# A change to a kernel

A Trainium2 kernel in raw Bass. Each change is traced through the code before it is run; then its result is given, and at the end why.

## The inputs

From the reference program:

~~~python
D_MODEL = 2048
BATCH = 1
SEQ = 256
DEPTH = 1
SSM_EXPAND = 2
D_INNER = SSM_EXPAND * D_MODEL
SSM_HEAD_DIM = 64
SSM_HEADS = D_INNER // SSM_HEAD_DIM
SSM_GROUPS = 8
SSM_STATE = 128
SSM_CONV = 4
SSM_CHUNK = 128
SSM_GN = SSM_GROUPS * SSM_STATE
SSM_CONV_DIM = D_INNER + 2 * SSM_GN
ATTN_HEADS = 32
ATTN_KV_HEADS = 4
ATTN_HEAD_DIM = 64
ATTN_GROUP = ATTN_HEADS // ATTN_KV_HEADS
ATTN_WIDTH = ATTN_HEADS * ATTN_HEAD_DIM
KV_WIDTH = ATTN_KV_HEADS * ATTN_HEAD_DIM
WINDOW = 128
N_BRANCH = 2
D_FF = 5632
FFN_CONV = 3
NORM_EPS = 1e-5
IN_SPLITS = (D_INNER, D_INNER + SSM_CONV_DIM, D_INNER + SSM_CONV_DIM + SSM_HEADS,
             D_INNER + SSM_CONV_DIM + SSM_HEADS + ATTN_WIDTH,
             D_INNER + SSM_CONV_DIM + SSM_HEADS + ATTN_WIDTH + KV_WIDTH,
             D_INNER + SSM_CONV_DIM + SSM_HEADS + ATTN_WIDTH + 2 * KV_WIDTH)
IN_PROJ_DIM = D_INNER + SSM_CONV_DIM + SSM_HEADS + ATTN_WIDTH + 2 * KV_WIDTH + N_BRANCH * D_MODEL
def setup_inputs(seed: int = 0) -> dict:
    key = jax.random.key(seed)
    ks = jax.random.split(key, 20)
    f32 = jnp.float32
    L = DEPTH
    def nrm(k, shape, scale):
        return jax.random.normal(k, shape, f32) * scale
    dt0 = jnp.exp(jax.random.uniform(ks[5], (L, SSM_HEADS), f32, np.log(1e-3), np.log(1e-1)))
    dt_bias = dt0 + jnp.log(-jnp.expm1(-dt0))
    return {
        'x': nrm(ks[0], (BATCH, SEQ, D_MODEL), 1.0),
        'attn_norm_w': 1.0 + nrm(ks[1], (L, D_MODEL), 0.02),
        'w_in': nrm(ks[2], (L, D_MODEL, IN_PROJ_DIM), D_MODEL ** -0.5),
        'ssm_conv_w': nrm(ks[3], (L, SSM_CONV, SSM_CONV_DIM), SSM_CONV ** -0.5),
        'ssm_conv_b': nrm(ks[4], (L, SSM_CONV_DIM), 0.02),
        'dt_bias': dt_bias,
        'a_log': jnp.log(jax.random.uniform(ks[6], (L, SSM_HEADS), f32, 1.0, 16.0)),
        'd_skip': 1.0 + nrm(ks[7], (L, SSM_HEADS), 0.02),
        'ssm_norm_w': 1.0 + nrm(ks[8], (L, D_INNER), 0.02),
        'attn_sinks': nrm(ks[9], (L, ATTN_HEADS), 0.5),
        'w_ssm_out': nrm(ks[10], (L, D_INNER, D_MODEL), D_INNER ** -0.5),
        'w_attn_out': nrm(ks[11], (L, ATTN_WIDTH, D_MODEL), ATTN_WIDTH ** -0.5),
        'w_o': nrm(ks[12], (L, D_MODEL, D_MODEL), D_MODEL ** -0.5),
        'ffn_norm_w': 1.0 + nrm(ks[13], (L, D_MODEL), 0.02),
        'w_ffn_in': nrm(ks[14], (L, D_MODEL, 2 * D_FF), D_MODEL ** -0.5),
        'ffn_conv_w': nrm(ks[15], (L, FFN_CONV, D_FF), FFN_CONV ** -0.5),
        'ffn_conv_b': nrm(ks[16], (L, D_FF), 0.02),
        'w_ffn_out': nrm(ks[17], (L, D_FF, D_MODEL), D_FF ** -0.5),
        'final_norm_w': 1.0 + nrm(ks[18], (D_MODEL,), 0.02),
    }
def setup_inputs(seed=0):
    import zlib
    import numpy as np
    out = dict(_drawn_inputs(seed))
    spreads = {}
    factors = {'attn_norm_w': 3.119,
     'ssm_conv_b': 3.874,
     'd_skip': 64.0,
     'ssm_norm_w': 5.382,
     'attn_sinks': 12.249,
     'ffn_norm_w': 3.886,
     'ffn_conv_b': 5.672,
     'final_norm_w': 8.07}
    for name, (base, spread) in spreads.items():
        noise = np.random.default_rng([zlib.crc32(name.encode()), seed]).standard_normal(out[name].shape)
        drawn = base * np.exp(spread * noise) if base else spread * noise
        out[name] = __import__('jax').numpy.asarray(drawn.astype(out[name].dtype))
    for name, factor in factors.items():
        out[name] = (out[name] * factor).astype(out[name].dtype)
    return out
~~~

## The kernel

This version passes the check below. Parts that the changes do not touch are left out, as marked.

~~~python
from contextlib import ExitStack
import concourse.bass as bass
from concourse import mybir
F32 = mybir.dt.float32
F32R = mybir.dt.float32r
ALU = mybir.AluOpType
ACT = mybir.ActivationFunctionType
AX = mybir.AxisListType
ds = bass.ds
P = 128
SEQ = 256
TT = SEQ // P
# ... lines 13 to 15 left out
SH, HD = 64, 64
G, NS = 8, 128
HG = SH // G
GW = DI // G
# ... lines 20 to 22 left out
TAPS, FTAPS = 4, 3
# ... lines 24 to 28 left out
C_C = C_B + G * NS
C_DT = C_C + G * NS
C_Q = C_DT + SH
C_K = C_Q + AH * HD
C_GS = C_K + 2 * KVH * HD
C_GA = C_GS + D
SLOTS = 4
# ... lines 36 to 41 stand in the diff
U_X, X_UN = U_G + G_UN * G, 16
U_Q, Q_UN = U_X + X_UN, 8
U_M, M_UN, M_IT = U_Q + Q_UN * (KVH - 1), 40, D // W5
U_O = U_M + M_UN * M_IT - 8
U_F, F_UN, F_IT = U_O + 32, 8, FF // W2
U_E, E_UN, E_IT = U_F + F_UN * F_IT, 2 * (FF // P) // 2, 2
# ... lines 48 to 51 left out
J_G = 1
J_X = J_G + 5 * G // 2
# ... lines 54 to 56 left out
H_G = 1
H_X = H_G + 5 * G
# ... lines 59 to 62 left out
for _n, _w in (("attn_norm", KD), ("ffn_norm", KD), ("conv_w", 48 * TAPS), ("conv_b", 48),
# ... lines 64 to 68 left out
def build(nc, x, params, w_in, w_ssm, w_attn, w_o, w_fi, w_fo, fnorm, out):
# ... lines 70 to 73 left out
    with ExitStack() as ctx:
        top = (nc.sbuf_base + 511) // 512 * 512
        end = nc.sbuf_usable_end
        def place(name, shape, at, dt=F32):
# ... lines 78 to 88 left out
        ident, top = place("ident", [P, P], top)
# ... lines 90 to 96 left out
        rt, top = place("rt", [P, SEQ], top)
        region = (top + 511) // 512 * 512
        KB, NA, NSM = 1024, 48, DI // P
# ... lines 100 to 123 left out
        ysum, a = place("ysum", [P, SEQ], a)
# ... lines 125 to 127 left out
        sv, a = place("sv", [P, 6, SEQ], a)
        szb, a = place("szb", [P, 4, SEQ], a)
        xd, a = place("xd", [P, TT, GW], a)
# ... lines 131 to 133 left out
        ysq, a = place("ysq", [P, 4, SEQ], region + 80 * KB)
# ... lines 135 to 142 left out
        dtt, a = place("dtt", [P, 2, TT, SH], a)
# ... lines 144 to 160 left out
        ps = ctx.enter_context(nc.psum_tensor("ps", [P, 8, 512], F32))
        A, B, M = 0, 2, 4
        def sem(name):
            return ctx.enter_context(nc.semaphore(name))
        raw_landed = [sem(f"raw_landed{i}") for i in range(SLOTS)]
        hi_ready, lo_ready, unit_used = sem("hi_ready"), sem("lo_ready"), sem("unit_used")
        pair_free = {A: sem("pair_a_free"), B: sem("pair_b_free")}
        x_landed = [sem(f"x_landed{j}") for j in range(4)]
        h1_landed = [sem(f"h1_landed{t}") for t in range(TT)]
        norm_landed, par_landed, fw_landed = sem("norm_landed"), sem("par_landed"), sem("fw_landed")
        ident_ready, consts_ready, squares_done = sem("ident_ready"), sem("consts_ready"), sem("squares_done")
        mean_ready, rstd_ready = sem("mean_ready"), sem("rstd_ready")
        panel_added, rb_ready, rt_turned = sem("panel_added"), sem("rb_ready"), sem("rt_turned")
        norm_turned, uh_ready, u_ready = sem("norm_turned"), sem("uh_ready"), sem("u_ready")
        dt_abs, dt_exp, dt_done, dt_turned, dtt_ready = (sem("dt_abs"), sem("dt_exp"), sem("dt_done"),
                                                         sem("dt_turned"), sem("dtt_ready"))
        cum_done, acol_ready, cum_stored = sem("cum_done"), sem("acol_ready"), sem("cum_stored")
        k_turned, kdup_ready, k_cur, v_cur = sem("k_turned"), sem("kdup_ready"), sem("k_cur"), sem("v_cur")
        q_scaled = sem("q_scaled")
        scores_done, logits_done, max_ready = sem("scores_done"), sem("logits_done"), sem("max_ready")
        exps_done, probs_ready, probs_turned, pt_ready = (sem("exps_done"), sem("probs_ready"),
                                                          sem("probs_turned"), sem("pt_ready"))
# ... lines 183 to 189 stand in the diff
        ah_ready, al_ready = sem("ah_ready"), sem("al_ready")
        half_kept, cs_ready = sem("second_half_kept"), sem("cs_ready")
        sgs_ready, sga_ready = sem("sgs_ready"), sem("sga_ready")
        merged, m_turned, mh_ready, ml_ready = sem("merged"), sem("m_turned"), sem("mh_ready"), sem("ml_ready")
        gs_ready, fconv_first, fconv_done, gelu_ready = (
            sem("gs_ready"), sem("fconv_first"), sem("fconv_done"), sem("gelu_ready"))
        ht_ready, hh_ready, hl_ready = sem("ht_ready"), sem("hh_ready"), sem("hl_ready")
        tile0_done = sem("tile0_done")
        y_final, out_written = (sem("y_final_vector"), sem("y_final_scalar")), sem("out_written")
        def pcol(name, i=0, n=1):
            return par[:, ds(i + PC[name], n)]
        block = ctx.enter_context(nc.Block())
        @block.sync
        def _(sp):
            def load_x(j):
                for t in range(TT):
                    c = slice(j * W5, (j + 1) * W5)
                    sp.dma_start(x_tok[:, t, c], x_v[t][:, c]).then_inc(x_landed[j], 16)
            def load(s, d, src, kt, w):
                if s >= SLOTS:
                    sp.wait_ge(lo_ready, d + (s - SLOTS + 1))
                dst = raw[:, s % SLOTS, 0:kt * w].rearrange("p (k n) -> p k n", k=kt)
                return sp.dma_start(dst, src)
            def stream(s, d, name, k0, kt, c, w):
                load(s, d, wv[name][:, k0:k0 + kt, ds(c, w)], kt, w).then_inc(raw_landed[s % SLOTS], 16)
# ... lines 215 to 221 left out
            sp.dma_start(par[:, 0:KD], params[:, 0:KD]).then_inc(norm_landed, 16)
# ... lines 223 to 230 left out
            keys(3)
            sp.dma_start(par[:, KD:PW], params[:, KD:PW]).then_inc(par_landed, 16)
            for i in range(4, 8):
                keys(i)
            stream(U_DT, 0, "in", 0, KD, C_DT, SH)
            def group(g, d):
# ... lines 237 to 242 stand in the diff
                columns(U_G + 16, d, "in", g * GW + (C_Z + W2), KD)
            def row_load(g):
                sp.dma_start(rows_b[:].rearrange("p h c n -> p (h c n)"),
                             cum_rows[g:g + 1, :].to_broadcast([P, HG * SEQ])).then_inc(rows_landed, 16)
            group(0, 0)
            sp.wait_ge(acol_ready, 1)
            sp.dma_start(cum_rows.rearrange("g (h n) -> (g h) n", h=HG), act_rows[:]).then_inc(cum_stored, 16)
            group_end(0, 0)
            sp.wait_ge(cum_stored, 16)
# ... lines 252 to 259 stand in the diff
            rows(U_X + 8, 0, "in", C_GS, KD)
            with sp.Fori(1, KVH) as q:
                for j in range(2):
                    columns(U_Q + 4 * j, (q - 1) * Q_UN, "in", q * (2 * W2) + (C_Q + j * W2), KD)
            def merge_block(d, n):
                rows(U_M, d, "ssm", n, DI // P)
                rows(U_M + 16, d, "in", n + C_GA, KD)
                rows(U_M + 24, d, "attn", n, KD)
            with sp.Fori(0, M_IT - 1) as m:
# ... lines 269 to 272 left out
            sp.wait_ge(ml_ready, 4)
            for t in range(TT):
                sp.dma_start(h1[:, t, :], x_v[t]).then_inc(h1_landed[t], 16)
            for j in range(1, 4):
                rows(U_O + 8 * j, 0, "o", j * W5, KD)
            sp.dma_start(fw[:], fnorm.to_broadcast([P, D])).then_inc(fw_landed, 16)
            with sp.Fori(0, F_IT) as f:
# ... lines 280 to 282 left out
            with sp.Fori(0, E_IT) as e:
                for j in range(2):
                    rows(U_E + (KF // 2) * j, e * E_UN, "fo", e * (2 * W5) + j * W5, KF)
            for t in range(TT):
                for j in range(2):
                    sp.wait_ge(y_final[j], t + 1)
                    sp.dma_start(out_v[t][:, OUT_COLS[j]], yw[:, t, OUT_COLS[j]]).then_inc(out_written, 16)
            sp.wait_ge(out_written, 16 * 2 * TT)
        @block.gpsimd
        def _(po):
            po.memset(ident[:], 0.0)
            po.drain()
            po.affine_select(out=ident[:], in_=ident[:], compare_op=ALU.not_equal, fill=1.0,
                             base=0, pattern=[[-1, P]], channel_multiplier=1).then_inc(ident_ready, 1)
            po.memset(neghalf[:], -0.5)
            po.memset(inv_w[:], 1.0 / GW)
            po.memset(masks[:], 1.0)
            po.memset(strict[:], 1.0)
            for h in range(AH):
                po.memset(nslope[:, h:h + 1], -2.0 ** (-8.0 / AH * (h + 1)))
            po.iota(disti[:, 0:P], [[-1, P]], base=0, channel_multiplier=1)
            po.iota(disti[:, P:3 * P], [[-1, 2 * P]], base=P, channel_multiplier=1)
            po.drain()
            for i in (0, 2):
                po.affine_select(out=masks[:, i, :], in_=masks[:, i, :], compare_op=ALU.is_ge, fill=0.0,
                                 base=0, pattern=[[1, P]], channel_multiplier=-1)
            po.affine_select(out=strict[:], in_=strict[:], compare_op=ALU.is_ge, fill=0.0,
                             base=-1, pattern=[[-1, P]], channel_multiplier=1)
            po.tensor_copy(dist[:], disti[:])
            po.drain()
            po.affine_select(out=dist[:, 0:P], in_=dist[:, 0:P], compare_op=ALU.is_ge, fill=BIG,
                             base=0, pattern=[[-1, P]], channel_multiplier=1)
            po.affine_select(out=dist[:, P:3 * P], in_=dist[:, P:3 * P], compare_op=ALU.is_ge, fill=BIG,
                             base=P, pattern=[[-1, 2 * P]], channel_multiplier=1)
            po.drain()
            po.affine_select(out=dist[:, P:3 * P], in_=dist[:, P:3 * P], compare_op=ALU.is_ge, fill=BIG,
                             base=-1, pattern=[[1, 2 * P]], channel_multiplier=-1).then_inc(consts_ready, 1)
            def root(n, t0=0, t1=TT):
                po.wait_ge(mean_ready, n)
                po.tensor_tensor(rstd[:, t0:t1], ssum[:, t0:t1], neghalf[:, t0:t1], ALU.pow).then_inc(rstd_ready, 1)
            root(1)
# ... lines 324 to 331 stand in the diff
                po.tensor_copy(vcur[:], vtok[:, :, ds(h * HD, HD)]).then_inc(v_cur, 1)
            def q_scaled_in(j, pair, n):
                po.wait_ge(pair_free[pair], n)
                q = qT[:, 2 * j:2 * j + 2, :]
                po.tensor_tensor(q, q, rt[:, None, :].to_broadcast([P, 2, SEQ]), ALU.mult).then_inc(q_scaled, 1)
            po.wait_ge(kdup_ready, 1)
            k_static(0)
            v_static(0)
            q_scaled_in(0, A, J_X + 1)
            q_scaled_in(1, B, J_X + 1)
            with po.Fori(1, KVH) as h:
                q_scaled_in(0, B, h + J_Q)
                po.wait_ge(scores_done, h * 4)
                k_static(h)
                q_scaled_in(1, A, h + J_Q)
                po.wait_ge(pv_done, h * 4)
# ... lines 348 to 352 left out
        def _(act):
# ... lines 354 to 361 left out
            def x_squares(t, j):
                for i in range(2):
                    act.wait_ge(x_landed[2 * j + i], 16 * TT)
                act.drain()
# ... lines 366 to 387 left out
            def dt_keep():
                act.wait_ge(unit_used, U_DT + 1)
                act.activation(hb[0:SH, 0], ps[0:SH, M + 1, SEQ:2 * SEQ], ACT.Copy)
                act.activation(hb[0:SH, 1], ps[SH:P, M + 1, 0:SEQ], ACT.Copy).then_inc(half_kept, 1)
# ... lines 392 to 409 left out
            def att_keep(h, i):
                act.wait_ge(pv_done, h * 4 + (i + 1))
                act.activation(acts[:, ds(h * 4 + (NSM + i), 1), :].rearrange("p a n -> p (a n)"),
                               ps[:, M + 3, SEQ:2 * SEQ], ACT.Copy).then_inc(attn_out, 1)
            def att_side(h, u, older=True, newer=True):
                if u == 1 and older:
# ... lines 416 to 418 left out
                if u == 3:
                    if older:
# ... lines 421 to 424 left out
                if u == 5:
                    if older:
# ... lines 427 to 434 left out
            def conv_start(n, tiles):
                act.wait_ge(cs_ready, n)
                for i, (slot, ch) in enumerate(tiles):
                    act.activation(cv[:, slot, :], cs[:, i, :], ACT.Identity,
                                   scale=pcol("conv_w", ch * TAPS + (TAPS - 1)), bias=pcol("conv_b", ch)) \
                        .then_inc(conv_first, 1)
            def silu_conv(k):
                act.wait_ge(conv_done, k * 3 + 3)
                act.activation(sv[:].rearrange("p a n -> p (a n)"), cv[:].rearrange("p a n -> p (a n)"),
                               ACT.Silu).then_inc(sv_ready, 1)
# ... lines 445 to 454 stand in the diff
                act.drain()
                for c in (0, 2):
                    act.activation(dec[:, :, c, :], dec[:, :, c, :], ACT.Exp, scale=-1.0)
            def cross_decays(k):
                for h in range(HG):
                    last = act.activation(dec[:, h, 1, :], rows_b[:, h, 1, :], ACT.Exp,
                                          bias=acol[:, 2, ds(k * HG + h, 1)])
                last.then_inc(decay_ready, 1)
            def rows_done(k):
                act.wait_ge(decay_ready, k + 1)
                act.sem_inc(rows_used, 1)
            def y_squares(k):
                act.wait_ge(y_gated, k + 1)
                act.activation(ysq[:], y[:], ACT.Square).then_inc(y_squared, 1)
            def group(g, odd, it, body):
                def release(q):
                    act.wait_ge(pair_free[(A, B)[(5 * odd + q) % 2]], it * 5 + ((5 * odd + q) // 2 + J_G + 1))
                def second(q, done):
                    release(q - 1)
                    half_keep((A, B)[(5 * odd + q) % 2], done)
                for u in range(G_UN):
                    hi_of(U_G + u, g * G_UN)
                    if u == 2 and not (isinstance(g, int) and g == 0):
                        second(-1, g * G_UN + U_G)
                    if u in (6, 10, 14, 18):
                        second(u // 4 - 1, g * G_UN + (U_G + u // 4 * 4))
                    if u == 7:
                        conv_start(g * 3 + 1, ((4, g + 32), (5, g + 40)))
                    if u == 11:
                        conv_start(g * 3 + 2, ((0, g * 4), (1, g * 4 + 1)))
# ... lines 485 to 506 stand in the diff
                if u == 4:
                    dt_exps()
                if u == 1:
                    act.wait_ge(unit_used, U_DT)
                    act.wait_ge(rb_ready, 1)
# ... lines 512 to 517 left out
                    last.then_inc(pair_free[B], 1)
                if u == 5:
                    act.wait_ge(k_turned, 1)
                    act.activation(kdup[:].rearrange("p (a h) n -> p a (h n)", a=2), ps[:, M + 2:M + 4, :],
                                   ACT.Copy, scale=HD ** -0.5).then_inc(kdup_ready, 1)
                if u == 15:
                    act.wait_ge(cum_done, 1)
# ... lines 525 to 535 stand in the diff
                    act.activation(dst[:, t, :], ps[:, pair + t, :], ACT.Sigmoid,
                                   scale=rstd1[:, t:t + 1]).then_inc(ready, 1)
            for u in range(X_UN):
                hi_of(U_X + u, 0)
                if u == 2:
                    act.wait_ge(pair_free[A], J_X)
                    half_keep(B, U_X)
                if u == 6:
                    act.wait_ge(pair_free[B], J_X)
                    half_keep(A, U_X + 4)
                if u == 10:
                    act.wait_ge(pair_free[A], J_X + 1)
                    half_keep(B, U_X + 8)
                ssd_side(G - 1, u, 13)
            def q_second(h):
                act.wait_ge(pair_free[B], h + J_Q)
                half_keep(A, h * Q_UN + U_Q)
            def q_block(h, body, older=True):
                for u in range(Q_UN):
                    hi_of(U_Q + u, h * Q_UN)
                    if u == 2 and older:
                        q_second(h)
                    if u == 6:
                        act.wait_ge(pair_free[A if older else B], h + J_Q)
                        half_keep(B, h * Q_UN + (U_Q + 4))
                    body(u)
            def first_head(u):
                if u == 3:
                    gate(sgs, A, U_X + X_UN, sgs_ready)
                if u == 7:
                    act.wait_ge(y_kept, G)
                att_side(0, u, older=False)
            q_block(0, first_head, older=False)
# ... lines 569 to 584 left out
            for u in range(M_UN):
# ... lines 586 to 598 left out
                elif u < 14:
                    act.drain()
# ... lines 601 to 621 left out
            def square_panel(n, j):
                act.wait_ge(panel_added, n)
                for t in range(TT):
                    act.drain()
# ... lines 626 to 649 left out
            def h_hi(f):
                act.wait_ge(ht_ready, f + 1)
                act.activation(hH[:, ds(f * 2, 2), :], ht[:], ACT.Copy).then_inc(hh_ready, 1)
            def gate_half(f):
                act.wait_ge(pair_free[B], f + J_OB)
                half_keep(A, f * F_UN + (U_F + 4))
            def value_half(f):
                act.wait_ge(pair_free[A], f + (J_OA + 1))
# ... lines 658 to 685 left out
            half = E_UN // 2
# ... lines 687 to 693 left out
            for t in range(TT):
                act.wait_ge(panel_added, 8 + t)
                act.drain()
# ... lines 697 to 701 left out
        def _(ve):
# ... lines 703 to 706 left out
            def mean(n, t0=0, t1=TT):
                ve.tensor_reduce(ssum[:, t0:t1, None], ss[:, t0:t1, 0:n], op=ALU.add, axis=AX.X)
                ve.drain()
                ve.tensor_scalar(ssum[:, t0:t1], ssum[:, t0:t1], 1.0 / D, EPS, ALU.mult, ALU.add).then_inc(mean_ready, 1)
# ... lines 711 to 718 left out
            ve.sem_inc(pair_free[A], 1)
# ... lines 720 to 726 left out
            def spread(n):
                ve.wait_ge(rstd_ready, n)
                ve.tensor_copy(rb[:], rstd[:, :, None].to_broadcast([P, TT, P])).then_inc(rb_ready, 1)
            def take_rt(n):
                ve.wait_ge(rt_turned, n)
                ve.tensor_copy(rt[:], ps[:, M, 0:SEQ])
                ve.drain()
            def halves(dst, pair, n):
                ve.wait_ge(half_kept, n)
                ve.tensor_tensor(dst, ps[:, pair:pair + 2, 0:SEQ], hb[:], ALU.add).then_inc(pair_free[pair], 1)
            def scaled(dst, pair, n):
                halves(dst, pair, n)
                ve.drain()
                return ve.tensor_tensor(dst, dst, rt[:, None, :].to_broadcast([P, 2, SEQ]), ALU.mult)
# ... lines 741 to 744 left out
            ve.drain()
# ... lines 746 to 750 left out
            def dt_take():
# ... lines 752 to 754 left out
                ve.drain()
                ve.tensor_tensor(W(0), W(0), hb[0:SH, 1], ALU.add)
                ve.drain()
                ve.tensor_tensor(W(0), W(0), rt[0:SH, :], ALU.mult)
                ve.drain()
                ve.tensor_scalar(W(0), W(0), par[0:SH, PC["dt_bias"]:PC["dt_bias"] + 1], None, ALU.add)
                ve.drain()
# ... lines 762 to 764 left out
            def atanh_start():
                ve.wait_ge(dt_exp, 1)
                ve.tensor_scalar(W(3), W(1), 2.0, None, ALU.add)
                ve.drain()
                ve.reciprocal(W(4), W(3))
                ve.drain()
                ve.tensor_tensor(W(3), W(1), W(4), ALU.mult)
                ve.drain()
                ve.tensor_tensor(W(4), W(3), W(3), ALU.mult)
                ve.drain()
                ve.tensor_scalar(W(5), W(4), 1.0 / 17, None, ALU.mult)
                ve.drain()
            def atanh_terms(*ns):
                for n in ns:
                    ve.scalar_tensor_tensor(out=W(5), in0=W(5), scalar=1.0 / n, in1=W(4), op0=ALU.add, op1=ALU.mult)
                    ve.drain()
            def dt_end():
                ve.scalar_tensor_tensor(out=W(5), in0=W(5), scalar=1.0, in1=W(3), op0=ALU.add, op1=ALU.mult)
                ve.drain()
                ve.scalar_tensor_tensor(out=W(0), in0=W(5), scalar=2.0, in1=W(2), op0=ALU.mult, op1=ALU.add)
                ve.drain()
                ve.tensor_scalar(W(6), W(0), dtw[:, 7, 0:1], -1.0, ALU.mult, ALU.mult).then_inc(dt_done, 1)
            ve.wait_ge(consts_ready, 1)
            def dt_side(u):
# ... lines 789 to 799 left out
                if u == 13:
                    ve.wait_ge(dt_turned, 1)
                    ve.tensor_copy(dtt[:].rearrange("p a c n -> p (a c n)"), ps[:, M, 0:2 * TT * SH]).then_inc(dtt_ready, 1)
# ... lines 803 to 809 left out
            def att_logits(h, i):
                S = stat[:, i]
                ve.wait_ge(scores_done, h * 4 + (i + 1))
                for j in range(2):
                    last = ve.scalar_tensor_tensor(out=lg[:, i, j, :], in0=dist[:],
                                                   scalar=nslope[:, ds(h * HK + (2 * i + j), 1)],
                                                   in1=ps[:, M + j, 0:3 * P], op0=ALU.mult, op1=ALU.add)
                last.then_inc(logits_done, 1)
                ve.drain()
                mx = pairs(S[:, 0, :])
                ve.tensor_reduce(mx[:, :, 0:1], lg[:, i, :, 0:P], op=ALU.max, axis=AX.X)
                ve.tensor_reduce(mx[:, :, 1:2], lg[:, i, :, P:3 * P], op=ALU.max, axis=AX.X)
                ve.drain()
                sink = par[:, ds(h * HK + (PC["sinks"] + 2 * i), 2)][:, :, None].to_broadcast([P, 2, 2])
                ve.tensor_tensor(pairs(S[:, 4, :]), mx, sink, ALU.max)
                ve.drain()
                ve.tensor_scalar(S[:, 1, :], S[:, 4, :], -1.0, None, ALU.mult)
                ve.tensor_tensor(pairs(S[:, 2, :]), sink, pairs(S[:, 4, :]), ALU.subtract).then_inc(max_ready, 1)
            def att_probs(h, i):
                S = stat[:, i]
                ve.wait_ge(exps_done, h * 4 + (i + 1))
                ve.tensor_tensor(S[:, 4, :], S[:, 3, :], S[:, 2, :], ALU.add)
                ve.drain()
                ve.reciprocal(S[:, 5, :], S[:, 4, :])
                ve.drain()
                r = pairs(S[:, 5, :])
                ve.tensor_tensor(lg[:, i, :, 0:P], lg[:, i, :, 0:P], r[:, :, 0:1].to_broadcast([P, 2, P]), ALU.mult)
                ve.tensor_tensor(lg[:, i, :, P:3 * P], lg[:, i, :, P:3 * P], r[:, :, 1:2].to_broadcast([P, 2, 2 * P]),
                                 ALU.mult).then_inc(probs_ready, 1)
            def att_first(h, u, older=True):
                if u in (0, 2) and older:
                    att_probs(h - 1, 2 + u // 2)
                if u in (4, 6):
                    att_probs(h, u // 2 - 2)
            def att_side(h, u, older=True):
                if u == 0 and older:
                    att_logits(h - 1, 3)
                if u in (2, 4, 6):
# ... lines 848 to 856 stand in the diff
                                                       scalar=pcol("conv_w", ch * TAPS + tap), in1=cv[:, slot, sh:SEQ],
                                                       op0=ALU.mult, op1=ALU.add)
# ... lines 859 to 892 stand in the diff
                    ve.wait_ge(decay_ready, k + 1)
                d = dec[:, 4 * half:4 * half + 4].rearrange("p h c n -> p h (c n)")
                m = cbm[:].rearrange("p c n -> p (c n)")[:, None, :].to_broadcast([P, 4, 3 * P])
                ve.tensor_tensor(d, d, m, ALU.mult).then_inc(g_ready, 1)
            def ssd_skip(k):
                ve.wait_ge(y_done, k + 1)
                for i in range(4):
                    o = (i % 2) * SEQ
                    last = ve.scalar_tensor_tensor(out=y[:, i, :], in0=sv[:, i, :], scalar=dch[:, ds(k * 4 + i, 1)],
                                                   in1=ps[:, M + 1 + i // 2, o:o + SEQ], op0=ALU.mult, op1=ALU.add)
                last.then_inc(y_skipped, 1)
            def ssd_gate(k):
                ve.wait_ge(sz_ready, k + 1)
# ... lines 906 to 913 stand in the diff
            def ssd_spread(k):
                ve.wait_ge(y_rstd, k + 1)
                ve.tensor_copy(rb[:], rstd[:, :, None].to_broadcast([P, TT, P])).then_inc(y_spread, 1)
            def ssd_scale(k):
                ve.wait_ge(y_rt, k + 1)
                for i in range(4):
                    last = ve.scalar_tensor_tensor(out=acts[:, ds(k * 4 + i, 1), :].rearrange("p a n -> p (a n)"),
# ... lines 921 to 932 stand in the diff
                    ve.drain()
                if u == at["low"]:
                    ssd_blocks(k, 0)
                if u == at["high"]:
                    ssd_blocks(k, 1)
                if u == at["skip"]:
                    ssd_skip(k)
                    ve.drain()
                if u == at["gate"]:
                    ssd_gate(k)
                if u == at["sum"]:
                    ssd_sum(k)
                if u == at["mean"]:
                    ssd_mean(k)
            group(0, 0, 0, dt_side)
            group(1, 1, 0, lambda u: ssd_side(0, u, older=False))
            with ve.Fori(1, G // 2) as it:
# ... lines 950 to 960 stand in the diff
                if u == 10:
                    halves(qT[:, 2:4, :], B, H_X + 2)
            ssd_spread(G - 1)
            def q_first(h, u):
                if u == 6:
                    ve.wait_ge(scores_done, h * 4 + 2)
                    halves(qT[:, 0:2, :], B, h * 2 + (H_Q + 1))
            def q_rest(h, u):
                if u == 2:
                    ve.wait_ge(scores_done, h * 4)
                    halves(qT[:, 2:4, :], A, h * 2 + H_Q)
            def branch_lo(n, dst, src, h):
                ve.wait_ge(ah_ready, n)
                ve.tensor_tensor(dst, src, h.bitcast(F32), ALU.subtract).then_inc(al_ready, 1)
            for u in range(Q_UN):
                att_first(0, u, older=False)
                lo_of(U_Q + u, 0)
                if u == 3:
                    ssd_scale(G - 1)
                q_first(0, u)
                att_side(0, u, older=False)
            with ve.Fori(1, KVH - 1) as h:
                for u in range(Q_UN):
# ... lines 984 to 988 left out
                    if u % 2 == 1:
                        c = ds(h * 16 + (2 * (u - 1) - 16), 4)
                        branch_lo(h * 4 + ((u + 1) // 2 - 4), aL[:, c, :], acts[:, c, :], aHs[:, c, :])
            def merge_ssm(m, d, u):
                if u == 18:
                    ve.wait_ge(unit_used, d + (U_M + 16))
                    ve.wait_ge(sgs_ready, m * TT + TT)
                    ve.tensor_tensor(mraw[:, :, ds(m * W5, W5)], ps[:, B:B + 2, :], sgs[:], ALU.mult) \
                        .then_inc(pair_free[B], 1)
            def merge_attn(m, done):
                ve.wait_ge(unit_used, done)
                ve.wait_ge(sga_ready, m * TT + TT)
                ve.tensor_tensor(sga[:], ps[:, B:B + 2, :], sga[:], ALU.mult).then_inc(pair_free[B], 1)
                ve.drain()
# ... lines 1003 to 1046 left out
            def add_panel(done, pair, j):
                ve.wait_ge(unit_used, done)
                cols = slice(j * W5, (j + 1) * W5)
                ve.tensor_tensor(h1[:, :, cols], h1[:, :, cols], ps[:, pair:pair + 2, :], ALU.add).then_inc(panel_added, 1)
# ... lines 1051 to 1069 left out
            def gate_scaled(f):
                scaled(gs[:], A, f * 2 + (H_F + 1)).then_inc(gs_ready, 1)
            def gate_rest(f):
                ve.wait_ge(fconv_first, f * 2 + 2)
                for tap in range(FTAPS - 1):
# ... lines 1075 to 1079 left out
                    if tap < FTAPS - 2:
                        ve.drain()
                last.then_inc(fconv_done, 1)
            def h_of(f):
                scaled(ht[:], B, f * 2 + (H_F + 2))
                ve.drain()
                ve.wait_ge(gelu_ready, f + 1)
                ve.tensor_tensor(ht[:], ht[:], gv[:], ALU.mult).then_inc(ht_ready, 1)
# ... lines 1088 to 1120 left out
            half = E_UN // 2
# ... lines 1122 to 1131 left out
            for t in range(TT):
# ... lines 1133 to 1136 left out
                ve.tensor_tensor(h1[:, t, cols], h1[:, t, cols], ps[:, B + t, :], ALU.add).then_inc(panel_added, 1)
                ve.drain()
# ... lines 1139 to 1142 left out
                ve.tensor_scalar(yw[:, t, OUT_COLS[0]], yw[:, t, OUT_COLS[0]], rstd[:, t:t + 1], None,
                                 ALU.mult).then_inc(y_final[0], 1)
        @block.tensor
        def _(pe):
# ... lines 1147 to 1183 left out
            def job(pair, n):
                pe.wait_ge(pair_free[pair], n)
# ... lines 1186 to 1228 left out
            def turn_keys():
                pe.wait_ge(pair_free[B], 1)
                for h in range(KVH):
                    for t in range(TT):
                        o = (h % 2) * SEQ + t * P
                        src = ktok[:, t, h].rearrange("p a d -> p (a d)")
# ... lines 1235 to 1259 left out
            def turn_probs(h, i):
# ... lines 1261 to 1263 left out
                else:
                    pe.wait_ge(y_kept, G)
                for j in range(2):
                    for c in range(3):
                        o = (3 * j + c) * P
                        last = pe.transpose(ps[:, M + 2 + o // 512, o % 512:o % 512 + P],
                                            lg[:, i, j, c * P:(c + 1) * P], ident[:])
                last.then_inc(probs_turned, 1)
            def values(h, i):
# ... lines 1273 to 1275 left out
                for j in range(2):
                    r = slice(j * HD, j * HD + HD)
                    p = pT[:, i % 2, j * 3 * P:(j + 1) * 3 * P]
                    pe.matmul(ps[r, M + 3, SEQ:2 * SEQ], vcur[:, 0, :], p[:, 0:SEQ], start=True, stop=False)
                    last = pe.matmul(ps[r, M + 3, SEQ + P:2 * SEQ], vcur[:, 1, :], p[:, SEQ:3 * P], start=False, stop=True)
                last.then_inc(pv_done, 1)
            def att_before(h, u, older=True):
                if u == 0:
                    if older:
                        values(h - 1, 2)
                    scores(h, 0)
                if u == 1 and older:
                    turn_probs(h - 1, 3)
                if u == 2:
                    if older:
# ... lines 1291 to 1295 left out
                    values(h, 0)
                    scores(h, 2)
                if u == 5:
                    turn_probs(h, 1)
                if u == 6:
                    values(h, 1)
# ... lines 1302 to 1317 stand in the diff
                        pe.wait_ge(g_ready, k * 2 + (1 + i // 2))
                    for j in range(2):
                        h, r = 2 * i + j, slice(j * HD, (j + 1) * HD)
                        out, c = ps[r, M + 1 + i // 2, (i % 2) * SEQ:(i % 2 + 1) * SEQ], slice(h * HD, (h + 1) * HD)
                        pe.matmul(out, xd[:, 0, c], dec[:, h, 0:2, :].rearrange("p c n -> p (c n)"), start=True, stop=False)
                        last = pe.matmul(out[:, P:SEQ], xd[:, 1, c], dec[:, h, 2, :], start=False, stop=True)
                last.then_inc(y_done, 1)
            def mean_y(k):
                pe.wait_ge(y_summed, k + 1)
                for t in range(TT):
                    last = pe.matmul(ps[:, M + 3, SEQ + t:SEQ + t + 1], ysum[:, t * P:(t + 1) * P], inv_w[:, 0:1],
                                     start=True, stop=True)
                last.then_inc(y_meaned, 1)
            def turn_root(k):
                pe.wait_ge(y_spread, k + 1)
# ... lines 1333 to 1343 stand in the diff
                    mean_y(k)
            def keys_after(u):
                if u == 1:
                    turn_keys()
                if u == 9:
# ... lines 1349 to 1351 left out
            def group(g, odd, it, after):
                for u in range(G_UN):
                    q = 5 * odd + u // 4
                    pair = (A, B)[q % 2]
                    if u % 4 == 0:
                        job(pair, it * 5 + (q // 2 + J_G))
                    if u < 4:
                        columns(U_G + u, g * G_UN, pair + u // 2, KD, 8 * (u % 2), 8, w=P)
                    else:
                        columns(U_G + u, g * G_UN, pair, KD, 4 * (u % 4), 4)
                    after(u)
            group(0, 0, 0, keys_after)
            pe.wait_ge(kdup_ready, 1)
            pe.wait_ge(acol_ready, 1)
            group(1, 1, 0, lambda u: ssd_after(0, u, older=False))
            with pe.Fori(1, G // 2) as it:
                for odd in range(2):
                    g = it * 2 + odd
                    group(g, odd, it, lambda u: ssd_after(g - 1, u))
# ... lines 1371 to 1481 left out
            half = E_UN // 2
# ... lines 1483 to 1499 left out
def kernel(**inputs):
# ... lines 1501 to 1506 left out
    def heads(v):
        return np.concatenate([v.reshape(SH, 1), np.zeros((P - SH, 1), np.float32)])
# ... lines 1509 to 1525 left out
~~~

## The check

Each version is built for the chip and then run in the instruction-level simulator with its race detector on. The run must end, and the outputs must be finite and agree with the reference within bounds. A version can fail by a data race, a semaphore race, a deadlock, NaN or inf, wrong values, a read of memory that it has not written, or a refusal by the build. The simulator fills memory that was never written with NaN and refuses most reads of bytes that still belong to an earlier tile. The race detector takes semaphore waits and drains, with what follows from them, as order. Queue order serves between TensorE's matmuls and transposes, except in the row-tile case below; on another engine it does not order a compute instruction's write after an earlier compute instruction's read, whatever the distance. It also counts as data races, when nothing orders them, two engines on one PSUM bank and 32-partition quadrant, reads included; two matmuls from different row tiles of one tiling mode into one bank and quadrant; and two Pool instructions in which different Q7 cores both read or both write the same 16 partitions, the cores being counted from each operand's start partition. A wait on an engine's compute instruction covers its earlier compute instructions. Most reads of SBUF or PSUM bytes last written under another tensor's name are refused, padding included.

## Change 1, to the kernel above

~~~diff
--- before.py
+++ after.py
@@ -36,6 +36,7 @@
 SLOT = 1024
 W2 = 256
 W5 = 512
+B32 = 32
 U_KV = 0
 U_DT = U_KV + 8
 U_G, G_UN = U_DT + 1, 20
@@ -183,7 +184,7 @@
         pv_done, attn_out = sem("pv_done"), sem("attn_out")
         sv_ready, z_scaled, rows_landed, rows_used = sem("sv_ready"), sem("z_scaled"), sem("rows_landed"), sem("rows_used")
         conv_first, conv_done, sz_ready = sem("conv_first"), sem("conv_done"), sem("sz_ready")
-        decay_ready, x_turned, g_ready = sem("decay_ready"), sem("x_turned"), sem("g_ready")
+        decay_ready, bc_done, g_ready = sem("decay_ready"), sem("bc_done"), sem("g_ready")
         y_done, y_skipped, y_gated, y_squared = sem("y_done"), sem("y_skipped"), sem("y_gated"), sem("y_squared")
         y_summed, y_meaned, y_mean_ready, y_rstd = sem("y_summed"), sem("y_meaned"), sem("y_mean_ready"), sem("y_rstd")
         y_spread, y_rt, y_kept = sem("y_spread"), sem("y_rt"), sem("y_kept")
@@ -237,6 +238,9 @@
                 for i in range(4):
                     stream(U_G + i, d, "in", 8 * (i % 2), 8, g * NS + (C_B, C_C)[i // 2], P)
                 columns(U_G + 4, d, "in", g * GW + C_X, KD)
+                if g:
+                    sp.wait_ge(rows_used, g)
+                    row_load(g)
                 columns(U_G + 8, d, "in", g * GW + (C_X + W2), KD)
                 columns(U_G + 12, d, "in", g * GW + C_Z, KD)
             def group_end(g, d):
@@ -252,8 +256,6 @@
             row_load(0)
             for g in range(1, G):
                 group(g, g * G_UN)
-                sp.wait_ge(rows_used, g)
-                row_load(g)
                 group_end(g, g * G_UN)
             columns(U_X, 0, "in", C_Q, KD)
             columns(U_X + 4, 0, "in", C_Q + W2, KD)
@@ -324,8 +326,22 @@
             def y_root(k):
                 po.wait_ge(y_mean_ready, k + 1)
                 po.tensor_tensor(rstd[:], ssum[:], neghalf[:], ALU.pow).then_inc(y_rstd, 1)
-            with po.Fori(0, G) as g:
-                y_root(g)
+            def z_scaled_in(odd, it, j):
+                q = 5 * odd + 3 + j
+                po.wait_ge(pair_free[(A, B)[q % 2]], it * 5 + (q // 2 + J_G + 1))
+                z = szb[:, 2 * j:2 * j + 2, :]
+                po.tensor_tensor(z, z, rt[:, None, :].to_broadcast([P, 2, SEQ]), ALU.mult).then_inc(z_scaled, 1)
+            def z_and_root(odd, it, k):
+                z_scaled_in(odd, it, 0)
+                if k is not None:
+                    y_root(k)
+                z_scaled_in(odd, it, 1)
+            z_and_root(0, 0, None)
+            z_and_root(1, 0, 0)
+            with po.Fori(1, G // 2) as it:
+                for odd in range(2):
+                    z_and_root(odd, it, it * 2 + (odd - 1))
+            y_root(G - 1)
             def k_static(h):
                 po.tensor_copy(kcur[:], kdup[:, ds(h, 1), :].rearrange("p a n -> p (a n)")).then_inc(k_cur, 1)
             def v_static(h):
@@ -445,10 +461,12 @@
             def silu_gate(k):
                 act.wait_ge(z_scaled, k * 2 + 2)
                 act.activation(szb[:], szb[:], ACT.Silu).then_inc(sz_ready, 1)
-            def drops(k, c):
-                if c == 0:
+            def drops(k, c, half, first=False):
+                if c == 0 and half == 0:
                     act.wait_ge(rows_landed, k * 16 + 16)
-                for h in range(HG):
+                    if not first:
+                        act.wait_ge(y_done, k)
+                for h in range(4 * half, 4 * half + 4):
                     act.activation(dec[:, h, 2 * c, :], rows_b[:, h, c, :], ACT.Relu, scale=-1.0,
                                    bias=acol[:, c, ds(k * HG + h, 1)])
             def decays(k):
@@ -485,22 +503,36 @@
                     if u == 15:
                         conv_start(g * 3 + 3, ((2, g * 4 + 2), (3, g * 4 + 3)))
                     body(u)
-            def ssd_side(k, u, at_squares=16):
-                if u == 0:
-                    drops(k, 0)
+            def ssd_side(k, u, at_squares=17):
                 if u == 1:
-                    drops(k, 1)
-                if u == 2:
                     silu_conv(k)
                 if u == 4:
                     silu_gate(k)
-                if u == 5:
-                    decays(k)
-                    cross_decays(k)
-                if u == 6:
-                    rows_done(k)
                 if u == at_squares:
                     y_squares(k)
+            def decay_side(k, u):
+                if 14 <= u < 18:
+                    drops(k, (u - 14) // 2, (u - 14) % 2)
+                if u == 18:
+                    decays(k)
+                if u == 19:
+                    cross_decays(k)
+                    rows_done(k)
+            def first_decays(u):
+                if u < 2:
+                    for half in range(2):
+                        drops(0, u, half, first=True)
+                if u == 5:
+                    decays(0)
+                    cross_decays(0)
+                if u == 6:
+                    rows_done(0)
+            def group_side(g, u):
+                ssd_side(g - 1, u)
+                decay_side(g, u)
+            def second_group_side(u):
+                first_decays(u)
+                group_side(1, u)
             def keys_side(u):
                 if u == 3:
                     dt_keep()
@@ -525,11 +557,11 @@
                     act.activation(acol[:].rearrange("p a n -> p (a n)"), ps[:, M + 1, 0:3 * SH], ACT.Copy)
                     act.activation(act_rows[:], ps[0:SH, M + 1, SEQ:2 * SEQ], ACT.Copy).then_inc(acol_ready, 1)
             group(0, 0, 0, keys_side)
-            group(1, 1, 0, lambda u: ssd_side(0, u))
+            group(1, 1, 0, second_group_side)
             with act.Fori(1, G // 2) as it:
                 for odd in range(2):
                     g = it * 2 + odd
-                    group(g, odd, it, lambda u: ssd_side(g - 1, u))
+                    group(g, odd, it, lambda u: group_side(g, u))
             def gate(dst, pair, done, ready):
                 act.wait_ge(unit_used, done)
                 for t in range(TT):
@@ -848,9 +880,10 @@
                     att_logits(h, u // 2 - 1)
             def conv_scaled(pair, n):
                 scaled(cs[:], pair, n).then_inc(cs_ready, 1)
-            def conv_rest(n0, tiles):
-                ve.wait_ge(conv_first, n0 + 2)
-                for tap in range(TAPS - 1):
+            def conv_taps(n0, tiles, t0, t1):
+                if t0 == 0:
+                    ve.wait_ge(conv_first, n0 + 2)
+                for tap in range(t0, t1):
                     sh = TAPS - 1 - tap
                     for i, (slot, ch) in enumerate(tiles):
                         last = ve.scalar_tensor_tensor(out=cv[:, slot, sh:SEQ], in0=cs[:, i, 0:SEQ - sh],
@@ -859,34 +892,48 @@
                         if tap == TAPS - 2 and i == 1:
                             last.then_inc(conv_done, 1)
                     ve.drain()
-            def gate_scaled_z(g, odd, it, j):
-                scaled(szb[:, 2 * j:2 * j + 2, :], (A, B)[(5 * odd + 3 + j) % 2], g * 5 + (H_G + 4 + j)).then_inc(z_scaled, 1)
+            def z_halves(g, odd, it, j):
+                halves(szb[:, 2 * j:2 * j + 2, :], (A, B)[(5 * odd + 3 + j) % 2], g * 5 + (H_G + 4 + j))
             def group(g, odd, it, body):
+                bc_tiles = (4, g + 32), (5, g + 40)
+                low_tiles = (0, g * 4), (1, g * 4 + 1)
+                high_tiles = (2, g * 4 + 2), (3, g * 4 + 3)
                 for u in range(G_UN):
                     lo_of(U_G + u, g * G_UN)
                     if u == 2 and not (isinstance(g, int) and g == 0):
-                        gate_scaled_z(g - 1, 1 - odd, it, 1)
+                        z_halves(g - 1, 1 - odd, it, 1)
                     if u in (6, 10, 14):
                         conv_scaled((A, B)[(5 * odd + u // 4 - 1) % 2], g * 5 + (H_G + u // 4))
                     if u == 7:
-                        conv_rest(g * 6, ((4, g + 32), (5, g + 40)))
+                        conv_taps(g * 6, bc_tiles, 0, 2)
+                    if u == 8:
+                        conv_taps(g * 6, bc_tiles, 2, 3)
                     if u == 11:
-                        conv_rest(g * 6 + 2, ((0, g * 4), (1, g * 4 + 1)))
-                    if u == 15:
-                        conv_rest(g * 6 + 4, ((2, g * 4 + 2), (3, g * 4 + 3)))
+                        conv_taps(g * 6 + 2, low_tiles, 0, 1)
+                    if u == 12:
+                        conv_taps(g * 6 + 2, low_tiles, 1, 3)
+                    if u in (16, 17, 18):
+                        conv_taps(g * 6 + 4, high_tiles, u - 16, u - 15)
                     body(u)
                     if u == 18:
-                        gate_scaled_z(g, odd, it, 0)
+                        z_halves(g, odd, it, 0)
             def heads(t):
                 return t.rearrange("p (h d) -> p h d", h=HG)
             def bc(t):
                 return t[:, :, None].to_broadcast([P, HG, HD])
-            def ssd_inputs(k):
-                ve.wait_ge(x_turned, k + 1)
+            def x_turn(k, q):
+                ve.wait_ge(sv_ready, k + 1)
+                src = sv[q * B32:(q + 1) * B32, 0:4, :].rearrange("p i (c n) -> p i c n", c=TT)
+                for j in range(P // B32):
+                    dst = xd[j * B32:(j + 1) * B32, :, :].rearrange("p c (i n) -> p i c n", i=4)
+                    ve.transpose(dst[:, :, :, q * B32:(q + 1) * B32], src[:, :, :, j * B32:(j + 1) * B32])
+            def ssd_cb(k):
+                ve.wait_ge(bc_done, k + 1)
                 ve.tensor_tensor(cbm[:].rearrange("p a n -> p (a n)"), ps[:, M, 0:3 * P],
                                  masks[:].rearrange("p a n -> p (a n)"), ALU.mult)
+            def ssd_inputs(k):
                 for c in range(TT):
-                    ve.tensor_tensor(heads(xd[:, c, :]), heads(ps[:, M + 1 + c, :]), bc(dtt[:, 0, c, ds(k * HG, HG)]),
+                    ve.tensor_tensor(heads(xd[:, c, :]), heads(xd[:, c, :]), bc(dtt[:, 0, c, ds(k * HG, HG)]),
                                      ALU.mult)
             def ssd_blocks(k, half):
                 if half == 0:
@@ -906,8 +953,9 @@
                 ve.tensor_tensor(y[:], y[:], szb[:], ALU.mult).then_inc(y_gated, 1)
             def ssd_sum(k):
                 ve.wait_ge(y_squared, k + 1)
-                ve.tensor_reduce(ysum[:, :, None], ysq[:].rearrange("p i n -> p n i"), op=ALU.add, axis=AX.X) \
-                    .then_inc(y_summed, 1)
+                ve.tensor_tensor(ysq[:, 0:2, :], ysq[:, 0:2, :], ysq[:, 2:4, :], ALU.add)
+                ve.drain()
+                ve.tensor_tensor(ysum[:], ysq[:, 0, :], ysq[:, 1, :], ALU.add).then_inc(y_summed, 1)
             def ssd_mean(k):
                 ve.wait_ge(y_meaned, k + 1)
                 ve.tensor_scalar(ssum[:], ps[:, M + 3, SEQ:SEQ + TT], EPS, None, ALU.add).then_inc(y_mean_ready, 1)
@@ -921,12 +969,16 @@
                                                    in0=y[:, i, :], scalar=pcol("ssm_norm", k * 4 + i),
                                                    in1=ps[:, M + 3, 0:SEQ], op0=ALU.mult, op1=ALU.mult)
                 last.then_inc(y_kept, 1)
-            STEPS = dict(inputs=5, low=8, high=9, skip=12, gate=13, sum=17, mean=19)
+            STEPS = dict(turn=(1, 2, 4, 5), cb=8, inputs=9, low=10, high=11, skip=14, gate=15, sum=18, mean=19)
             def ssd_side(k, u, at=STEPS, older=True):
                 if u == 0 and older:
                     ssd_spread(k - 1)
                 if u == 3 and older:
                     ssd_scale(k - 1)
+                if u in at["turn"]:
+                    x_turn(k, at["turn"].index(u))
+                if u == at["cb"]:
+                    ssd_cb(k)
                 if u == at["inputs"]:
                     ve.drain()
                     ssd_inputs(k)
@@ -950,11 +1002,11 @@
                 for odd in range(2):
                     g = it * 2 + odd
                     group(g, odd, it, lambda u: ssd_side(g - 1, u))
-            LAST_STEPS = dict(inputs=5, low=7, high=8, skip=11, gate=12, sum=13, mean=15)
+            LAST_STEPS = dict(turn=(1, 2, 4, 5), cb=4, inputs=6, low=7, high=8, skip=11, gate=12, sum=13, mean=15)
             for u in range(X_UN):
                 lo_of(U_X + u, 0)
                 if u == 2:
-                    gate_scaled_z(G - 1, 1, 0, 1)
+                    z_halves(G - 1, 1, 0, 1)
                 ssd_side(G - 1, u, LAST_STEPS)
                 if u == 6:
                     halves(qT[:, 0:2, :], A, H_X + 1)
@@ -1302,16 +1354,13 @@
                     scores(h, 3)
                 if u == 7:
                     turn_probs(h, 2)
-            def turn_x(k, first=False):
+            def b_dot_c(k, first=False):
                 pe.wait_ge(sv_ready, k + 1)
                 if not first:
                     pe.wait_ge(y_skipped, k)
                 pe.matmul(ps[:, M, 0:2 * P], sv[:, 4, 0:P], sv[:, 5, :], start=True, stop=True)
-                pe.matmul(ps[:, M, 2 * P:3 * P], sv[:, 4, P:SEQ], sv[:, 5, P:SEQ], start=True, stop=True)
-                for c in range(TT):
-                    for i in range(4):
-                        last = pe.transpose(ps[:, M + 1 + c, i * P:(i + 1) * P], sv[:, i, c * P:(c + 1) * P], ident[:])
-                last.then_inc(x_turned, 1)
+                pe.matmul(ps[:, M, 2 * P:3 * P], sv[:, 4, P:SEQ], sv[:, 5, P:SEQ], start=True, stop=True) \
+                    .then_inc(bc_done, 1)
             def y_of(k):
                 for i in range(4):
                     if i % 2 == 0:
@@ -1333,11 +1382,11 @@
                 for t in range(TT):
                     last = pe.transpose(ps[:, M + 3, t * P:(t + 1) * P], rb[:, t, :], ident[:])
                 last.then_inc(y_rt, 1)
-            def ssd_after(k, u, older=True, at=(2, 9, 16)):
+            def ssd_after(k, u, older=True, at=(2, 10, 17)):
                 if u == 0 and older:
                     turn_root(k - 1)
                 if u == at[0]:
-                    turn_x(k, not older)
+                    b_dot_c(k, not older)
                 if u == at[1]:
                     y_of(k)
                 if u == at[2]:
~~~

### Trace

1. Hunks in order.
- `B32 = 32`: a constant for 32-partition blocks.
- Semaphore `x_turned` replaced by `bc_done`, one for one.
- SP: `row_load(g)` moves into `group`, between units 7 and 8.
- Pool: loop of `y_root` becomes `z_and_root`; it scales `szb` by `rt`, waits `pair_free`, increments `z_scaled`.
- ACT: `drops` split by half, with a wait on `y_done`; decays move from group k+1 to group k, units 14–19, except k=0; `dec`, `rows_b`. Squares go to unit 17.
- DVE: conv taps spread over units; `z_halves` drops the multiply; `x_turn` transposes `sv` into `xd`; `ssd_cb` split from `ssd_inputs`; `ssd_sum` becomes two adds over `ysq`; new `STEPS` and `LAST_STEPS`.
- PE: `turn_x` becomes `b_dot_c` (bank M only); `ssd_after` at (2, 10, 17).

2. SP. Does the moved wait stall the pipe? For g=1, units 0–7 are issued, then `sp.wait_ge(rows_used, g)` needs 1. `first_decays` gives it at ACT u=6, which needs units up to 6, already issued. For g=4, `rows_used` 4 comes from `rows_done(3)` at u=19 of group 3, before any group 4 unit. For g=7, `rows_done(6)` likewise. One row load is in flight at a time, so `rows_landed` at `k * 16 + 16` is met only by its own load. The overwrite of `rows_b` follows `act.wait_ge(decay_ready, k + 1)`, which covers the Relu reads as well. No stall, no race.

3. ACT and `dec`. Does writing decays for k early overwrite the block that PE still reads for k-1? In group 1, u=14, `act.wait_ge(y_done, k)` needs 1, reached when `y_of(0)` ends (PE u=10). That one wait precedes all four `drops` calls. The DVE in-place product precedes `y_of` through `g_ready`, so it is ordered too. In group 7 the value is 7, from `y_of(6)`. The Exp in `decays` has `act.drain()` in front; `cross_decays` writes only plane 1 and increments `decay_ready` after it. DVE waits for `decay_ready` k+1 in group k+1. For k=0, `first=True` skips a wait that has nothing to protect.

4. Can ACT at u=14 hang? PE u=10 needs `g_ready` 2 from DVE u=11. DVE u=11 waits for `conv_first` from ACT u=11, which waits for `cs_ready` from DVE u=10. DVE u=8 waits for `bc_done` from PE u=2, after ACT u=1. Every edge points backwards from ACT u=14. PE u=17 waits for `y_summed`, made at DVE u=18, which waits for `y_squared` from ACT u=17, then `y_gated` from DVE u=15. DVE u=18 uses unit 18's low half; PE has by then consumed units up to 17. Of PE's units, ACT's `second` at 18 needs only those up to 15 consumed. The bodies of `hi_of` and `lo_of` are left out, but running one unit ahead was already needed by the old pair 16/17. The waits form no cycle.

5. Pool counts. Group 0, j=0: q=3, bank pair B, value 0+1+1+1 = 3. B starts at 1 and gains one each for q=1 and q=3, so 3 means exactly that q=3 was evacuated. Group 1, j=1: q=9, B, 4+2 = 6; five B jobs plus 1 give 6. With it=2, odd=0, j=1: q=4, A, 10+4 = 14; A had 1 plus ten, then q=0, 2, 4: 14. The formula agrees with `release`.

6. Does Pool's order deadlock? For group g: z0 (DVE u=18), `y_root(g-1)` (DVE u=19), z1 (DVE u=2 of the next group). DVE at u=0 waits on `y_rstd`, which needs only the first two. ACT `silu_gate` at u=4 needs `z_scaled` 2k+2, after z1. After the loop `y_root(G - 1)` follows z1 of group 7 from X unit 2. Increments total 16. All ordered.

7. `szb` overwrite: DVE `z_halves` at u=18 follows its own read in `ssd_gate` at u=15. Queue order is not enough for write after read, but `conv_taps` ends with `ve.drain()` at u=16. For j=1 there are many drains between. Pool reads after `pair_free`, which `halves` increments on the very write; ACT reads after `z_scaled`; `ssd_gate` after `sz_ready`. `rt` was written by DVE before those halves, so it is covered.

8. Conv taps. Tap 2 increments `conv_done` at u=8, 12 and 18: three per group, as `k * 3 + 3` needs. Each tap is drained before the next. `cs` is rewritten at u=10 and 14, after the drains at 8 and 12; the ACT read of `cs` is covered by `conv_first`. The high tiles keep `cs` until u=18, and the next write is u=6.

9. `x_turn` arithmetic and legality. Source `[32, 4, 2, 32]`, channel i·128+q·32+r, token c·128+j·32+s; destination partition j·32+s, plane c, column i·128+q·32+r. GW = 512, so i=4, n=128 fits. The sixteen block-column calls tile all of `xd`. The Trainium skill's VectorE page describes the DVE transpose as a grid of independent 32×32 blocks, SBUF to SBUF; here each 32-element inner run is one block, so block transposes give the full turn. There is one input, start partitions 0/32/64/96, three free dims. The skill does not say whether fp32 is accepted or how nested free dims are walked; that is a residual risk.

10. `x_turn` order. Data: `sv_ready` k+1. Overwriting `xd`: PE's reads of k-1 ended at `y_done`, awaited by `ssd_skip(k-1)` on the same engine. `ve.drain()` at the inputs step separates the transposes from the in-place scaling, and another follows before the blocks. `cbm`, written at u=8 (X: u=4), is drained before `ssd_blocks`. Does ACT overwrite `sv` while DVE still turns it? `silu_conv` waits for the third `conv_done`, at u=18, after turns and skip; PE's read precedes through `bc_done`. Covered.

11. PSUM. `b_dot_c` writes bank 4 after `y_skipped` k, past the earlier `ssd_cb`. The first call follows `sv_ready`, hence DVE's `dtt` read of bank 4. Banks 5 and 6 lose the turned x; `y_of` writes them after `g_ready`, following `ssd_skip(k-1)`; at the first call `acol_ready` and `kdup_ready` cover ACT's reads. Two `start=True` matmuls in bank 4 have disjoint columns and neither accumulates later. Bank 7 is untouched in order.

12. `ssd_sum`: an in-place add over equal patterns, a drain, then `ysum`. Slots 0+2 and 1+3 sum all four. `ysum` was freed by `y_meaned` in `ssd_mean(k-1)`. ACT rewrites `ysq` after a later `y_gated`.

13. X phase: `LAST_STEPS` has turns at 1, 2, 4, 5, cb 4, inputs 6, low 7; PE's steps there are left out, but the old wait at 5 implies an early product, and later steps are unchanged. Placement lines are mostly left out, so aliasing of `xd` at the earlier group 1 u=1 cannot be checked.

14. Weighing: no fault was found. The riskiest new access is ACT's early write of `dec` under PE's reads, closed by `act.wait_ge(y_done, k)`; next is the fp32 block transpose, closed by the index walk and `ve.drain()`. The forecast is a pass, with the transpose's legality and unseen aliasing as doubt.

Verdict before the run: it passes the check (chance of passing: 80 in 100).

### Result

The version passed the check.

## Why change 1 passed

A near version failed with a data race:

~~~text
RaceCondition: Single-core race (core 0)
WRITE(cs_96) without proper synchronization with prior op READ(cs_96) which is DVE instruction #79, but this WRITE is only synchronized with DVE instructions through #78.
Prior Instruction I-4438 : DVE TensorScalarPtr out=[dt.float32@cv_87_set+1:[[1536, 128], [1, 255]]] in=[dt.float32@cs_96_set:[[512, 128], [1, 255]], dt.float32@par_53_set+34:[[578, 128], [1, 1]], dt.float32@cv_87_set+1:[[1536, 128], [1, 255]]] op0=AluOpType.mult reverse0=False op1=AluOpType.add reverse1=False apply_transpose=False is_tensor_scalar_addr=False is_scalar_tensor_tensor=True is_tensor_tensor_scan=False negate_second_output=False 
[cut]
~~~

From that version to this one:

~~~diff
--- before.py
+++ after.py
@@ -886,6 +886,4 @@
                 for tap in range(t0, t1):
                     sh = TAPS - 1 - tap
-                    if tap:
-                        ve.drain()
                     for i, (slot, ch) in enumerate(tiles):
                         last = ve.scalar_tensor_tensor(out=cv[:, slot, sh:SEQ], in0=cs[:, i, 0:SEQ - sh],
@@ -894,4 +892,5 @@
                         if tap == TAPS - 2 and i == 1:
                             last.then_inc(conv_done, 1)
+                    ve.drain()
             def z_halves(g, odd, it, j):
                 halves(szb[:, 2 * j:2 * j + 2, :], (A, B)[(5 * odd + 3 + j) % 2], g * 5 + (H_G + 4 + j))
~~~

The easiest place to break was `cs`. `conv_scaled` rewrites it on DVE at u=10, 14 and the next group's u=6, while `conv_taps` on DVE has just read it. The case's rule is that queue order on DVE does not order a write after an earlier read, whatever the distance. What holds is the unconditional `ve.drain()` that ends every tap: at u=8 after tap 2 of the B/C tiles, at u=12 after tap 2 of the low tiles, and at u=18 for the high tiles. The passing kernel's `conv_rest` had the same trailing drain.

The near version drained only in front of a tap, under `if tap:`, so `conv_taps` put no drain behind its last tap. Its message fits. I-4438 reads `cs_96` with 255 columns and writes `cv_87_set+1`, which is sh=1 (tap 2), slot 0, so the first low tile at u=12. The unsynchronised write is then likely `conv_scaled` at u=14. Ordering reached only "#78", likely through the drain before tap 2, and the read is #79. Moving the drain behind the tap closes that pair. Elsewhere `act.wait_ge(y_done, k)` guards the early rewrite of `dec`.

The trace in hindsight. The forecast was right. Step 8 decided it: "Each tap is drained before the next", with `cs` rewritten "at u=10 and 14, after the drains at 8 and 12". The drain behind the last tap at 12 is the one whose absence the near version's message reports, while its drains between taps stood, though step 14 ranked `dec` as the riskiest access instead. 

The run settles two doubts for the checker: the fp32 block transpose of step 9 is accepted and its index walk gives right values, and the unseen placement of `xd` in step 13 causes no race or refused read. Steps 4 (`hi_of` and `lo_of` bodies), 9 (the transpose's dtype) and 13 (PE's last phase, placements) rested partly on left-out lines or on silence of the Trainium skill. Behaviour on a chip was not run.

To carry over. When a loop of DVE operations is split into pieces spread over several steps, check that a drain, or a wait that covers the read, stands between the last read of a shared buffer and the same engine's rewrite of it; a drain only between iterations does not by itself cover the last reads.
